# A change to a kernel

A Trainium2 kernel in raw Bass. Each change is traced through the code before it is run; then its result is given, and at the end why.

## The inputs

From the reference program:

~~~python
D_MODEL = 1024
BATCH = 1
SEQ = 256
DEPTH = 2
N_A_LAYERS = (DEPTH + 1) // 2
N_B_LAYERS = DEPTH // 2
DIFF_HEAD_DIM = 64
DIFF_V_DIM = 2 * DIFF_HEAD_DIM
DIFF_HEADS = D_MODEL // DIFF_V_DIM
MOBA_HEAD_DIM = 64
MOBA_HEADS = D_MODEL // MOBA_HEAD_DIM
MOBA_BLOCK = 256
MOBA_TOPK = 3
D_FF = 4 * D_MODEL
REL_BUCKETS = 32
REL_MAX_DIST = 128
REL_HEADS = 2 * DIFF_HEADS
Q_BLOCK = 128
DEEPNORM_ALPHA = (2 * DEPTH) ** 0.25
DEEPNORM_BETA = (8 * DEPTH) ** -0.25
LN_EPS = 1e-5
DEPTH_2 = 1
EPS = 1e-6
NEG_INF = -1e30
FORCE_SCORE = 1e9
ROPE_THETA = 500000.0
A_HEADS = 8
A_KV_HEADS = 2
A_HEAD_DIM = 64
A_ROPE_DIM = A_HEAD_DIM // 4
CMP_LEN = 32
CMP_STRIDE = 16
CMP_HIDDEN = 256
SLC_LEN = 64
SLC_TOPK = 16
WINDOW = 512
A_WIDTH = A_HEADS * A_HEAD_DIM
A_KV_WIDTH = A_KV_HEADS * A_HEAD_DIM
B_HEADS = 8
Q_LORA = 256
KV_LORA = 128
B_NOPE = 64
B_ROPE = 32
B_V = 64
B_QK = B_NOPE + B_ROPE
B_WIDTH = B_HEADS * B_V
MIX_WIDTH = A_WIDTH + B_WIDTH
IN_WIDTH = sum(IN_SIZES)
P_HEADS = 8
def setup_inputs(seed=0):
    out = dict(first_inputs(seed))
    for name, value in second_inputs(seed + 1).items():
        if name != "x":
            out[name + "_2"] = value
    return out
def setup_inputs(seed=0):
    import zlib
    import numpy as np
    out = dict(_drawn_inputs(seed))
    spreads = {}
    factors = {'lam_a': 8.0,
     'subln_a': 8.0,
     'norm1_gain_2': 3.508,
     'nsa_q_gain_2': 8.0,
     'nsa_kc_gain_2': 8.0,
     'nsa_ks_gain_2': 8.0,
     'nsa_kw_gain_2': 8.0,
     'mla_q_lora_gain_2': 8.0,
     'mla_kv_lora_gain_2': 6.851,
     'mla_q_gain_2': 8.0,
     'mla_k_gain_2': 8.0,
     'out_gain_a_2': 5.706,
     'out_gain_b_2': 5.029,
     'norm2_gain_2': 8.0,
     'peer_w_q_2': 5.319,
     'peer_sub_keys_2': 5.234,
     'peer_u_2': 5.833,
     'peer_v_2': 5.228}
    for name, (base, spread) in spreads.items():
        noise = np.random.default_rng([zlib.crc32(name.encode()), seed]).standard_normal(out[name].shape)
        drawn = base * np.exp(spread * noise) if base else spread * noise
        out[name] = __import__('jax').numpy.asarray(drawn.astype(out[name].dtype))
    for name, factor in factors.items():
        out[name] = (out[name] * factor).astype(out[name].dtype)
    return out
~~~

## The kernel

This version passes the check below. Parts that the changes do not touch are left out, as marked.

~~~python
from contextlib import ExitStack, contextmanager
import math
import numpy as np
import concourse.bass as bass
from concourse import mybir
F32 = mybir.dt.float32
F32R = mybir.dt.float32r
U32 = mybir.dt.uint32
I32 = mybir.dt.int32
ALU = mybir.AluOpType
ACT = mybir.ActivationFunctionType
X = mybir.AxisListType.X
P = 128
D = 1024
S = 256
NT = S // P
NB = D // P
HALF = 512
HEADS = 16
HD = 64
# ... lines 21 to 26 left out
BIG = 1e30
# ... lines 28 to 32 left out
QK = 96
# ... lines 34 to 54 left out
def shape_constants():
    t = np.arange(S)
    causal = np.where(t[None, :] > t[:, None], BIG, 0.0)
    causal = np.concatenate([causal[:P, :P], causal[P:, :]], axis=1)
    end = 16 * np.arange(N_CMP) + 31
    seen = end[None, :] <= t[:, None]
# ... lines 61 to 65 left out
    count = np.broadcast_to(np.arange(TOPK), (P, TOPK))
    return np.concatenate([np.eye(P), causal, cmp_mask.reshape(P, -1), row_seen, count],
                          axis=1).astype(np.float32)
CO_ID, CO_CAUSAL, CO_CMP, CO_SEEN, CO_COUNT, CO_END = np.cumsum(
    [0, P, 384, 2 * NT * 2 * N_CMP, NT, TOPK]).tolist()
LAST_GROUPS = (0, 4), (4, 8), (8, 10), (10, 12), (12, 14), (14, 15), (15, 16)
class Count:
    def __init__(self, engine):
        self.engine = engine
        self.seen, self.trip, self.per = {}, None, {}
    def skip(self, name, n=1):
        self.seen[name] = self.seen.get(name, 0) + n
    def take(self, name, n=1):
        self.skip(name, n)
        return self.seen[name] if self.trip is None else self.trip * self.per[name] + self.seen[name]
    @contextmanager
    def loop(self, trips, **per):
        before = dict(self.seen)
# ... lines 84 to 91 left out
def spread(ap, *dims):
    return bass.AP(ap.tensor, ap.offset, [list(ap.ap[0])] + [list(d) for d in dims])
# ... lines 94 to 97 left out
def build(nc, T, out):
    with ExitStack() as ctx:
        sems = {}
        def sem(name):
            if name not in sems:
                sems[name] = ctx.enter_context(nc.semaphore(name))
            return sems[name]
# ... lines 105 to 108 left out
        causal = const[:, CO_CAUSAL:CO_CMP]
# ... lines 110 to 115 left out
        with ExitStack() as over:
# ... lines 117 to 124 left out
            hT_low, hT_high = hT_both[:, 0, :, :], hT_both[:, 1, :, :]
            act_high = split("act_high", [P, 2, HALF])
        with ExitStack() as over:
            hT_low_qkv = split("hT_low_qkv", [P, NB, S])
# ... lines 129 to 182 left out
        ms_in, ms_out = piece(24 * NT), piece(24 * NT)
# ... lines 184 to 190 left out
        gain_mq, gain_mk, gain_cq, gain_ckv = piece(QK), piece(QK), piece(256), piece(128)
# ... lines 192 to 199 left out
        kcv = av[0:30, 5544:5672]
# ... lines 201 to 204 left out
        c_sco, v_blocks, kcT = au[:, 0:512], au[:, 1536:1792], au[:, 1792:1852]
        c_prob, c_probT = (qkT[:, n, :, :].rearrange("p a s -> p (a s)") for n in range(2))
        mk_sq = av[:, 6144:7680]
        mq = au[:, 2048:3584].rearrange("p (t h n) -> p t h n", t=NT, n=QK)
# ... lines 209 to 213 left out
        loraT = relu[:, :, :].rearrange("p a n -> p (a n)")[:, 0:768].rearrange("p (c s) -> p c s", c=3)
# ... lines 215 to 263 left out
        ps = [ctx.enter_context(nc.psum_tensor(f"ps{i}", [P, HALF], F32)) for i in range(4)]
# ... lines 265 to 268 left out
        def cols(w, at, n=256):
# ... lines 270 to 385 left out
        def _(pe):
# ... lines 387 to 414 left out
            def keep_turning(bank, n):
                for _ in range(n):
                    pe.transpose(ps[bank][:, 0:P], ident, ident)
# ... lines 418 to 431 left out
            def values():
# ... lines 433 to 448 left out
                count.skip("acc_ready", 4)
            def value_product(layer, c, k):
                last = product(ps[k][:, :], [x[:, c, (k // 2) * P:(k // 2) * P + P] for x in (hT_high, hT_low_qkv)],
# ... lines 452 to 456 left out
            def turn_tile(src, t):
                pe.wait_ge(sem("h_ready"), count.take("h_ready"))
                for c in range(NB):
                    last = pe.transpose(ps[4 + 2 * t + c // 4][:, (c % 4) * P:(c % 4 + 1) * P], src[:, t, c * P:(c + 1) * P],
                                        ident)
# ... lines 462 to 475 stand in the diff
                for c in range(4):
                    for k in (2, 3):
                        last = value_product(1, c, k)
                    if c:
                        last.then_inc(sem(("", "qk0_used", "w0_used", "w1_used")[c]), 1)
# ... lines 481 to 492 left out
            def scores(q, k, banks, rows_of=lambda m: slice(64 * m, 64 * m + 64)):
                for m in range(2):
                    pe.matmul(ps[banks[m]][:, 0:P], q(m)[:, 0:P], k(m)[:, 0:P], start=True, stop=True)
                for m in range(2):
                    pe.matmul(ps[banks[m]][:, P:384], q(m)[:, P:S], k(m)[:, 0:S], start=True, stop=True)\
                        .then_inc(sem("scores_ready"), 1)
# ... lines 499 to 621 left out
            def out_pair(j, between=lambda: None):
# ... lines 623 to 628 left out
                last.then_inc(sem(("w1_used", "w0_used")[j]), 1)
            def last_out_pairs(turned=True):
# ... lines 631 to 651 left out
                pe.sem_inc(sem("w1_used"), 1)
            def up(b, first=False, pair=1):
                for fb in range(2):
                    for c in range(NB):
# ... lines 656 to 660 left out
                        high, low = (x[:, at:at + P] for x in w_split[pair])
# ... lines 662 to 675 left out
            def down(b, first=False):
                pe.wait_ge(sem("act_ready"), count.take("act_ready"))
                for fb in range(2):
                    take_half(0, fb, 2 * b + 1)
                    for k in range(4):
                        last = down_product(b, fb, k, first)
                last.then_inc(sem("w0_used"), 1)
            def last_downs():
                pe.wait_ge(sem("act_ready"), count.take("act_ready"))
                for fb in range(2):
                    take_half(0, fb, 1)
                for k in range(2):
                    for fb in range(2):
                        down_product(0, fb, k)
                pe.wait_ge(sem("act_ready"), count.take("act_ready"))
                for fb in range(2):
                    take_half(1, fb, 3)
                for k in range(2):
                    for fb in range(2):
                        down_product(1, fb, k, final=True)
# ... lines 696 to 704 stand in the diff
                pe.sem_inc(sem("mlp_done"), 1)
            def mlp():
# ... lines 707 to 735 left out
            def key_scores(j, early=None):
# ... lines 737 to 740 left out
                else:
                    pe.wait_ge(sem("pq_ready"), count.take("pq_ready", 1 if early else 3))
# ... lines 743 to 892 left out
            def hybrid_attention():
                def in_product(c, k):
                    a = (k % 4) * HALF
                    z = min(a + HALF, C_END)
                    last = product(ps[k][:, 0:z - a], [x[:, c, (k // 4) * P:(k // 4) * P + P] for x in (hT_high, hT_low)],
# ... lines 898 to 901 left out
                def take_in(c, half):
                    name = w_in_names[c]
# ... lines 904 to 910 stand in the diff
                        turn_tile(h, 1)
# ... lines 912 to 917 stand in the diff
                    for n, k in enumerate((4, 5, 6, 7) if c < 3 else (0, 1, 4, 5, 2, 3, 6, 7)):
# ... lines 919 to 924 left out
                pe.sem_inc(sem("w1_used"), 1)
# ... lines 926 to 970 left out
                count.skip("qk0_landed", 16 * 8)
                count.skip("qk1_landed", 16 * 8)
# ... lines 973 to 985 left out
                                         start=(b == 0), stop=(b == 1))
# ... lines 987 to 993 stand in the diff
                pe.wait_ge(sem("nat_ready"), count.take("nat_ready"))
# ... lines 995 to 1020 left out
                units = [nsa_unit(branch, f) for branch in range(2) for f in range(4)] + [mla_unit(f) for f in range(4)]
                scores(units[0][0], units[0][1], (0, 1))
# ... lines 1023 to 1043 stand in the diff
                    for head in range(2):
                        for t in range(NT):
                            last = pe.transpose(ps[bank][0:QK, head * S + t * P:head * S + t * P + P],
                                                (mq, mk)[n // 4][:, t, 2 * (n % 4) + head, :], ident)
                    last.then_inc(sem("m_turned_a"), 1)
                pe.wait_ge(sem("c_out"), count.take("c_out", 2))
                for u in range(2, len(units) + 2):
# ... lines 1051 to 1060 stand in the diff
                        turn_out(0, 4)
                    if u == 13:
# ... lines 1063 to 1067 left out
                    weigh(u % 2, units[u - 2][2], HD)
# ... lines 1069 to 1093 left out
        def _(sc):
# ... lines 1095 to 1115 left out
            def split_high(slot, pair, free=None, width=2048, halves=range(2)):
                if 0 in halves:
                    sc.wait_ge(sem(f"raw{slot}_landed"), count.take(f"raw{slot}_landed", 16))
                if free:
                    sc.wait_ge(sem(free), count.take(free))
                for half in halves:
                    part = slice(half * D, min((half + 1) * D, width))
                    sc.activation(w_split[pair][0][:, part], ring[:, slot, part], ACT.Copy)\
                        .then_inc(sem("w_high"), 1)
# ... lines 1125 to 1144 left out
            def centred_squares(t):
                sc.wait_ge(sem("mean_known"), count.take("mean_known"))
# ... lines 1147 to 1161 left out
            def exps(b):
                for m in range(2):
                    for t, (a, z) in enumerate(((0, P), (P, 384))):
                        sc.wait_ge(sem("sco_ready"), count.take("sco_ready"))
                        sc.activation(prob[:, b, m, a:z], sco[:, b, m, a:z], ACT.Exp, bias=peak[:, b, m, t:t + 1],
                                      scale=-1.0, accum_out=total[:, b, m, t:t + 1]).then_inc(sem("probs_ready"), 1)
# ... lines 1168 to 1222 left out
            def mix_blocks():
# ... lines 1224 to 1228 left out
                exps(0)
                take_projection(1, 0)
                sc.wait_ge(sem("qk_split1"), count.take("qk_split1", 8))
                split_high(0, 1)
# ... lines 1233 to 1237 left out
                exps(1)
                take_turned_high(reverse=True, pairs=(1,))
                split_high(1, 3)
                split_high(2, 2, halves=(0,))
                take_mix(1, 4)
# ... lines 1243 to 1248 stand in the diff
                    take_turned_high()
# ... lines 1250 to 1259 left out
                else:
                    v_high(1, 0)
                    v_high(1, 1)
                    layer_norm(meanwhile=lambda: v_high(1, 2), by_tile=True)
                    v_high(1, 3, "w1_used")
# ... lines 1265 to 1288 left out
            def out_and_mlp(turned=False):
# ... lines 1290 to 1298 stand in the diff
                take_turned_high()
                split_high(2, 1, "w1_used")
                def step(b, more=True, first=False):
# ... lines 1302 to 1306 left out
                    if first:
                        split_high(2 * b + 1, 0)
                    elif more:
                        split_high(2 - 2 * b, 1)
                    sc.wait_ge(sem("act_squared"), count.take("act_squared"))
                    sc.activation(act_high[:, b, :], act_sq[:, b, :], ACT.Copy).then_inc(sem("act_high"), 1)
                    if more and not first:
                        split_high(2 * b + 1, 0, "w0_used")
# ... lines 1315 to 1430 left out
            def hybrid_attention():
                sc.wait_ge(sem("act_input_ready"), count.take("act_input_ready"))
                sc.activation(trig, reduced, ACT.Sin).then_inc(sem("trig_gates_ready"), 1)
                for k in range(4):
# ... lines 1435 to 1439 left out
                    sc.activation(sq[:, 1, a:z], ps[4 + k][:, 0:z - a], ACT.Square, scale=ms_out[:, 45:46])\
                        .then_inc(sem("sq_a"), 1)
# ... lines 1442 to 1451 left out
                for a, z in ((C_Q, C_KC), (C_KS, C_VW)):
                    sc.activation(sq[:, 0, a:z], proj[:, 0, a:z], ACT.Square).then_inc(sem("sq_a"), 1)
# ... lines 1454 to 1460 left out
                sc.activation(loraT[:, 2, :], ps[2][:, 0:S], ACT.Copy).then_inc(sem("loraT_ready"), 1)
# ... lines 1462 to 1467 left out
                def take_queries_of(t):
                    sc.wait_ge(sem("a_side_done"), count.take("a_side_done"))
                    q = mq[:, t, :, :].rearrange("p h n -> p (h n)")
                    sc.activation(q[:, 0:HALF], ps[4 + 2 * t][:, :], ACT.Copy)
                    sc.activation(q[:, HALF:768], ps[5 + 2 * t][:, 0:256], ACT.Copy).then_inc(sem("mq_a"), 1)
                def square_queries(t):
                    sc.wait_ge(sem("mq_a"), count.take("mq_a"))
                    sc.activation(flat_sco[:, 768 * t:768 * t + 768], mq[:, t, :, :].rearrange("p h n -> p (h n)"), ACT.Square)\
                        .then_inc(sem("sq_a"), 1)
                take_queries_of(0)
                square_queries(0)
# ... lines 1479 to 1485 stand in the diff
                    sc.activation(mk[:, t, :, HD:QK], spread(proj[:, t, C_KR:C_END], (0, MLA_HEADS), (1, 32)), ACT.Copy)\
                        .then_inc(sem("mkv_a"), 1)
# ... lines 1488 to 1500 left out
                for half in range(2):
                    last = sc.activation(kcT[half * HD:half * HD + HD, 30 * half:30 * half + 30],
# ... lines 1503 to 1511 stand in the diff
                    sc.activation((mqT, mkT)[n // 4][:, 2 * (n % 4):2 * (n % 4) + 2, :],
                                  ps[bank][0:QK, :].rearrange("p (h s) -> p h s", h=2), ACT.Copy).then_inc(sem("mT_a"), 1)
                def square_keys(t):
                    sc.wait_ge(sem("mkv_a"), count.take("mkv_a"))
                    sc.activation(mk_sq[:, 768 * t:768 * t + 768], mk[:, t, :, :].rearrange("p h n -> p (h n)"), ACT.Square)\
                        .then_inc(sem("sq_a"), 1)
# ... lines 1518 to 1536 stand in the diff
                        take_out(u - 12, u - 8)
# ... lines 1538 to 1548 left out
            count.skip("w0_used")
            count.skip("nat_ready", 3)
# ... lines 1551 to 1567 left out
        def _(po):
# ... lines 1569 to 1582 left out
            def power(dst, src, ready, done):
                po.wait_ge(sem(ready), count.take(ready))
                po.tensor_tensor(dst, src, neg_half[:, 0:src.shape[-1]] if len(src.shape) == 2 else neg_half, ALU.pow)\
                    .then_inc(sem(done), 1)
# ... lines 1587 to 1617 left out
            def rms(n, w):
                power(ms_out[:, n:n + w], ms_in[:, n:n + w], "ms_ready", "rms_ready")
# ... lines 1620 to 1632 left out
            po.memset(v_blocks, 0.0)
# ... lines 1634 to 1636 left out
            rms(24, 4)
            rms(12, 12)
            rms(0, 12)
# ... lines 1640 to 1647 stand in the diff
                po.wait_ge(sem("rope_step"), count.take("rope_step", 4))
# ... lines 1649 to 1656 stand in the diff
                po.sem_inc(sem("mqk_ready"), 1)
            def rotate_shared_key():
                po.tensor_tensor(spread(key_rope, (32, NT), (1, 32)), proj[:, :, C_KR:C_END],
                                 spread(gain_mk[:, HD:QK], (0, NT), (1, 32)), ALU.mult).then_inc(sem("rope_step"), 1)
                po.wait_ge(sem("rope_step"), count.take("rope_step"))
# ... lines 1662 to 1664 left out
            def scale_keys(t):
                at = 16 + 8 * t
                power(ms_out[:, at:at + 8], ms_in[:, at:at + 8], "ms_ready", "rope_step")
                po.wait_ge(sem("rope_step"), count.take("rope_step"))
                scale = ms_out[:, at:at + 8]
                po.tensor_tensor(mk[:, t, :, 0:HD], mk[:, t, :, 0:HD], spread(scale, (1, 8), (0, HD)), ALU.mult)\
                    .then_inc(sem("rope_step"), 1)
# ... lines 1672 to 1677 stand in the diff
                scale_keys(t)
            po.sem_inc(sem("mqk_ready"), 1)
            def half_rms(n):
                po.wait_ge(sem("squares_summed"), count.take("squares_summed"))
                po.tensor_scalar(ms_in[:, n:n + 1], sq_sum[:, n:n + 1], 1.0 / HALF, EPS, ALU.mult, ALU.add)\
                    .then_inc(sem("mean_ready"), 1)
                power(ms_out[:, n:n + 1], ms_in[:, n:n + 1], "mean_ready", "rms_ready")
            def row_rms(t):
# ... lines 1686 to 1688 left out
                po.tensor_scalar(ms_in[:, 4 + t:5 + t], sq_sum[:, t:t + 1], 1.0 / D, EPS, ALU.mult, ALU.add)\
                    .then_inc(sem("mean_ready"), 1)
                count.skip("mean_ready")
                power(ms_out[:, 4 + t:5 + t], ms_in[:, 4 + t:5 + t], "mean_ready", "rms_ready")
# ... lines 1693 to 1745 left out
        def _(ve):
            count = Count(ve)
            def then(ins):
                ins.then_inc(sem("v_chain"), 1)
                ve.wait_ge(sem("v_chain"), count.take("v_chain"))
# ... lines 1751 to 1760 left out
            def take_turned_low(low=hT_low, reverse=False, pairs=range(4)):
                for c in pairs:
# ... lines 1763 to 1765 left out
                    dst, src, high = low[:, part, :], ps[bank][:, :], hT_high[:, part, :].bitcast(F32)
# ... lines 1767 to 1772 left out
            def split_low(slot, pair, width=2048, halves=range(2)):
                for half in halves:
                    ve.wait_ge(sem("w_high"), count.take("w_high"))
                    part = slice(half * D, min((half + 1) * D, width))
# ... lines 1777 to 1784 stand in the diff
                                     hT_high[:, part, t * P:(t + 1) * P].bitcast(F32), ALU.subtract).then_inc(sem("hT_split"), 1)
            def v_low(layer, c):
                ve.wait_ge(sem("w_high"), count.take("w_high"))
                high, low = v_parts[layer][c]
                ve.tensor_tensor(low, ring[:, c // 2, (c % 2) * D:(c % 2 + 1) * D], high.bitcast(F32), ALU.subtract)\
                    .then_inc(sem(f"w{c % 2}_split"), 1)
# ... lines 1791 to 1794 left out
            def add_bias(b, banks, table):
                for m in range(2):
                    ve.wait_ge(sem("scores_ready"), count.take("scores_ready"))
                    for t, (a, z) in enumerate(((0, P), (P, 384))):
                        ve.tensor_tensor_reduce(sco[:, b, m, a:z], ps[banks[m]][:, a:z], table(m)[:, a:z], 1.0, 3e38,
                                                ALU.add, ALU.min, peak[:, b, m, t:t + 1]).then_inc(sem("sco_ready"), 1)
# ... lines 1801 to 1825 left out
            def mix_squares(b):
# ... lines 1827 to 1833 left out
                ve.sem_inc(sem("ms_ready"), 1)
            def mix_out(f, b):
                ve.wait_ge(sem("rms_ready"), count.take("rms_ready"))
# ... lines 1837 to 1840 left out
            def mix_blocks():
                for f in range(8):
# ... lines 1843 to 1855 left out
                    if f == 6:
                        split_low(0, 1)
                        take_turned_low(hT_low_qkv, reverse=True, pairs=(0,))
                take_turned_low(hT_low_qkv, reverse=True, pairs=(1,))
                split_low(1, 3)
                mix_squares(0)
                mix_out(6, 0)
                take_turned_low(hT_low_qkv, reverse=True, pairs=(2,))
                ve.wait_ge(sem("weighed"), count.take("weighed", 8))
                split_low(2, 2, halves=(0,))
# ... lines 1866 to 1871 stand in the diff
                for m in range(2):
# ... lines 1873 to 1879 left out
            def out_low(pairs):
                for c in pairs:
                    ve.wait_ge(sem("hT_high"), count.take("hT_high"))
                    part = slice(2 * c, 2 * c + 2)
                    ve.tensor_tensor(hT_low_qkv[:, part, :], natT[:, part, :], hT_high[:, part, :].bitcast(F32),
                                     ALU.subtract).then_inc(sem("hT_split"), 1)
            def plain_blocks():
                for f in range(8):
# ... lines 1888 to 1902 left out
                    if f == 6:
                        ve.sem_inc(sem("nat_ready"), 2)
                        split_low(0, 1)
                out_low((1,))
                split_low(1, 3)
# ... lines 1908 to 1912 left out
            def attention_layer(layer):
                v_low(layer, 0)
                if layer == 0:
                    take_turned_low(hT_low_qkv)
                    v_low(0, 1)
                    v_low(0, 2)
# ... lines 1919 to 1925 stand in the diff
                    v_low(layer, c)
# ... lines 1927 to 1933 left out
                count.skip("acc_ready", 2)
# ... lines 1935 to 1953 left out
            def mean(t):
                then(ve.tensor_scalar(neg_mean[:, t:t + 1], part_sum[:, 2 * t:2 * t + 1],
                                      part_sum[:, 2 * t + 1:2 * t + 2], -1.0 / D, ALU.add, ALU.mult))
                ve.sem_inc(sem("mean_known"), 1)
# ... lines 1958 to 1965 left out
            def layer_norm(s):
# ... lines 1967 to 1975 left out
                scale(s, 0).then_inc(sem("h_ready"), 1)
# ... lines 1977 to 1993 stand in the diff
            def out_and_mlp(s):
                if s == 0:
                    take_turned_low(hT_low_qkv, reverse=True, pairs=(3,))
# ... lines 1997 to 2003 stand in the diff
                split_low(2, 1)
                def step(b, more=True, first=False):
# ... lines 2006 to 2016 left out
                    if first:
                        split_low(2 * b + 1, 0)
# ... lines 2019 to 2030 left out
            def rms_of(src, at, width, n_cols=1):
# ... lines 2032 to 2035 left out
                ve.tensor_scalar(ms_in[:, at:at + n_cols], sq_sum[:, at:at + n_cols], 1.0 / width, EPS, ALU.mult,
                                 ALU.add).then_inc(sem("ms_ready"), 1)
            def wide_scale(t, gain):
                ve.wait_ge(sem("rms_ready"), count.take("rms_ready"))
# ... lines 2040 to 2042 left out
            def in_low(c, halves=range(2)):
                high, low = w_in_pairs[w_in_place[c]]
                for half in halves:
                    a, z = ((0, D), (D, C_END))[half]
                    ve.wait_ge(sem("w_high"), count.take("w_high"))
                    ve.scalar_tensor_tensor(out=low[:, a:z], in0=ring[:, c % 4, a:z], scalar=gain1_turned[:, c:c + 1],
                                            in1=high[:, a:z].bitcast(F32), op0=ALU.mult, op1=ALU.subtract)\
                        .then_inc(sem(w_in_names[c] + "_split"), 1)
# ... lines 2051 to 2076 left out
            def hybrid_attention():
                for k in range(4):
# ... lines 2079 to 2081 left out
                    if k == 0:
                        ve.wait_ge(sem("rms_ready"), count.take("rms_ready", 2))
# ... lines 2084 to 2087 left out
                ve.wait_ge(sem("sq_a"), count.take("sq_a", 4))
# ... lines 2089 to 2091 left out
                ve.tensor_scalar(ms_in[:, 26:28], sq_sum[:, 26:28], 1.0 / 128, EPS, ALU.mult, ALU.add)\
                    .then_inc(sem("ms_ready"), 1)
                def head_means(t):
# ... lines 2095 to 2098 left out
                    ve.tensor_scalar(ms_in[:, 12 * t:12 * t + 12], sq_sum[:, 12 * t:12 * t + 12], 1.0 / HD, EPS,
                                     ALU.mult, ALU.add).then_inc(sem("ms_ready"), 1)
                head_means(1)
                ve.wait_ge(sem("rms_ready"), count.take("rms_ready"))
# ... lines 2103 to 2110 left out
                ve.wait_ge(sem("sq_a"), count.take("sq_a", 2))
# ... lines 2112 to 2120 left out
                for t in (1, 0):
                    ve.wait_ge(sem("rms_ready"), count.take("rms_ready"))
# ... lines 2123 to 2129 left out
                def low_rank_mean(at, squares):
                    n = squares.shape[-1] // QK
                    ve.wait_ge(sem("sq_a"), count.take("sq_a"))
                    then(ve.tensor_reduce(sq_sum[:, at:at + n], squares.rearrange("p (g d) -> p g d", d=QK), X, ALU.add))
                    ve.tensor_scalar(ms_in[:, at:at + n], sq_sum[:, at:at + n], 1.0 / QK, EPS, ALU.mult, ALU.add)\
                        .then_inc(sem("ms_ready"), 1)
                ve.wait_ge(sem("kcv_done"), count.take("kcv_done"))
                then(ve.tensor_copy(kcv, ps[2][0:30, 0:P]))
                then(ve.tensor_tensor_reduce(kc_sq, kcv[:, 0:HD], kcv[:, 0:HD], 1.0, 0.0, ALU.mult, ALU.add,
                                             sq_sum[0:30, 32:33]))
                ve.tensor_scalar(var_eps[0:30, 0:1], sq_sum[0:30, 32:33], 1.0 / HD, EPS, ALU.mult, ALU.add)\
                    .then_inc(sem("kc_ms_ready"), 2)
                ve.wait_ge(sem("kc_rms_ready"), count.take("kc_rms_ready"))
                kc = kc_twice[:, 0:HD]
                then(ve.scalar_tensor_tensor(out=kc, in0=kcv[:, 0:HD], scalar=rstd[0:30, 0:1], in1=gain_kc[0:30, :],
                                             op0=ALU.mult, op1=ALU.mult))
                rope(spread(kc[:, 0:8], (0, 1), (0, 1), (1, 8)), spread(kc[:, 8:16], (0, 1), (0, 1), (1, 8)),
# ... lines 2147 to 2156 stand in the diff
                for t in range(NT):
                    last = ve.tensor_tensor(spread(c_sco[:, 256 * t:], (32, 8), (1, 30)),
# ... lines 2159 to 2163 left out
                add_bias(0, (0, 1), lambda m: causal)
                low_rank_mean(8, flat_sco[:, 768:1536])
# ... lines 2166 to 2168 left out
                then(ve.tensor_tensor(spread(c_share, (8, 2), (1, 8)), spread(c_share, (8, 2), (1, 8)),
                                      spread(row_seen, (1, 2), (0, 8)), ALU.mult))
# ... lines 2171 to 2188 stand in the diff
                    then(ve.reciprocal(share[:, b, :, :], total[:, b, :, :]))
                    f = u % 4
# ... lines 2191 to 2208 left out
                def out_scale(n):
                    half, t = divmod(n, NT)
                    ve.wait_ge(sem("rms_ready"), count.take("rms_ready"))
                    part = nat[:, t, half * HALF:(half + 1) * HALF]
                    ve.scalar_tensor_tensor(out=part, in0=part, scalar=ms_out[:, n:n + 1],
                                            in1=wide_gain[:, 1, half * HALF:(half + 1) * HALF], op0=ALU.mult,
                                            op1=ALU.mult).then_inc(sem("nat_ready"), 1)
# ... lines 2216 to 2233 stand in the diff
                out_scale(2)
# ... lines 2235 to 2237 left out
            def query_rms():
                ve.wait_ge(sem("peer_sq_done"), count.take("peer_sq_done"))
                ve.scalar_tensor_tensor(out=ms_in[:, 0:2], in0=ps[7][:, 0:2], scalar=1.0 / 256, in1=query_eps, op0=ALU.mult,
                                        op1=ALU.add).then_inc(sem("ms_ready"), 1)
# ... lines 2242 to 2245 left out
            def first_query_rms(t):
                ve.wait_ge(sem("peer_sq_done"), count.take("peer_sq_done"))
                ve.scalar_tensor_tensor(out=ms_in[:, t:t + 1], in0=ps[7][:, t:t + 1], scalar=1.0 / 256,
                                        in1=query_eps[:, t:t + 1], op0=ALU.mult, op1=ALU.add).then_inc(sem("ms_ready"), 1)
            def first_key_scores(t):
                ve.wait_ge(sem("rms_ready"), count.take("rms_ready"))
# ... lines 2252 to 2254 left out
            def first_eights(t):
                if t == 0:
                    ve.wait_ge(sem("rms_ready"), count.take("rms_ready"))
# ... lines 2258 to 2448 left out
            def row_scale(t):
                ve.wait_ge(sem("rms_ready"), count.take("rms_ready"))
                return ve.scalar_tensor_tensor(out=nat[:, t, :], in0=h[:, t, :], scalar=ms_out[:, 4 + t:5 + t],
                                               in1=wide_gain[:, 2, :], op0=ALU.mult, op1=ALU.mult)
            def peer():
# ... lines 2454 to 2461 left out
                ve.wait_ge(sem("rms_ready"), count.take("rms_ready"))
                ve.tensor_scalar(neg_top, top[:, 0:1], ms_out[:, 0:1], -1.0, ALU.mult, ALU.mult).then_inc(sem("top_ready"), 1)
# ... lines 2464 to 2491 left out
            ve.sem_inc(sem("nat_ready"), 1)
# ... lines 2493 to 2499 stand in the diff
            angles()
            for gain, scale in ((gain_q, -(HD ** -0.5)), (gain_mq, -(QK ** -0.5))):
                then(ve.tensor_scalar(gain, gain, scale, None, ALU.mult))
            then(ve.tensor_tensor(gain_mq[:, 0:HD], gain_mq[:, 0:HD], gain_mk[:, 0:HD], ALU.mult))
            for c in range(3, NB):
                in_low(c)
# ... lines 2506 to 2514 left out
    arrays.update(peer_uv=np.concatenate([peer_u, peer_v], axis=1),
                  peer_wq=np.ascontiguousarray(peer_w_q.reshape(NB, P, P_HEADS, 256).transpose(2, 1, 0, 3)
                                               .reshape(P_HEADS, P, 2048)))
# ... lines 2518 to 2520 left out
        both = np.stack([q, k]).reshape(2, NB, P, NB, P)
        return np.ascontiguousarray(both.transpose(3, 2, 0, 1, 4).reshape(NB, P, 2 * D))
    w_in_a, w_kv, w_q = arrays.pop("w_in_a")[0], arrays.pop("w_kv_shared"), arrays.pop("w_q_b")[0]
    arrays.update(v_a=by_chunk(w_in_a[:, 2 * D:]), qk_a=by_head_pair(w_in_a[:, :D], w_in_a[:, D:2 * D]),
                  v_b=by_chunk(w_kv[:, D:]), qk_b=by_head_pair(w_q, w_kv[:, :D]))
    arrays.update(const=shape_constants(), buckets=bucket_table(), freqs=rope_frequencies())
# ... lines 2527 to 2533 left out
~~~

## The check

Each version is built for the chip and then run in the instruction-level simulator with its race detector on. The run must end, and the outputs must be finite and agree with the reference within bounds. A version can fail by a data race, a semaphore race, a deadlock, NaN or inf, wrong values, a read of memory that it has not written, or a refusal by the build. The simulator fills memory that was never written with NaN and refuses most reads of bytes that still belong to an earlier tile.

## Change 1, to the kernel above

~~~diff
--- before.py
+++ after.py
@@ -462,14 +462,13 @@
                     if c % 4 == 3:
                         last.then_inc(sem("turned_s"), 1)
             def values_by_tile():
-                turn_tile(h, 0)
                 pe.wait_ge(sem("hT_split"), count.take("hT_split"))
                 for c in range(4):
+                    if c == 3:
+                        turn_tile(h, 1)
                     pe.wait_ge(sem(f"w{c % 2}_split"), count.take(f"w{c % 2}_split"))
                     if c % 2:
                         pe.sem_inc(sem(f"ring{c // 2}_used"), 1)
-                    if c == 3:
-                        turn_tile(h, 1)
                     for k in range(2):
                         value_product(1, c, k)
                 pe.wait_ge(sem("hT_split"), count.take("hT_split", 2))
@@ -696,9 +695,11 @@
                 for k in (2, 3):
                     for fb in range(2):
                         last = down_product(0, fb, k)
-                last.then_inc(sem("w0_used"), 1)
-                for k in (2, 3):
+                    if k == 3:
+                        last.then_inc(sem("w0_used"), 1)
                     for fb in range(2):
+                        if (k, fb) == (3, 1):
+                            turn_tile(h, 0)
                         down_product(1, fb, k, final=True)
                 pe.wait_ge(sem("acc_ready"), count.take("acc_ready", 4))
                 pe.sem_inc(sem("w1_used"), 1)
@@ -904,7 +905,6 @@
                     pe.wait_ge(sem(name + "_split"), count.take(name + "_split"))
                     if half:
                         pe.sem_inc(sem(f"ring{c % 4}_used"), 1)
-                turn_tile(h, 0)
                 pe.wait_ge(sem("hT_split"), count.take("hT_split"))
                 for c in range(3):
                     if c == 2:
@@ -912,6 +912,9 @@
                     for k in range(4):
                         if k % 2 == 0:
                             take_in(c, k // 2)
+                        if c == 0 and k == 2:
+                            count.skip("mean_known", 4 * NT - 1)
+                            pe.wait_ge(sem("mean_known"), count.take("mean_known"))
                         in_product(c, k)
                 pe.wait_ge(sem("hT_split"), count.take("hT_split", 3))
                 for c in range(NB):
@@ -987,7 +990,7 @@
                 last.then_inc(sem("kcv_done"), 1)
                 def key_values(t):
                     for n in range(2):
-                        last = pe.matmul(ps[6 + n][:, :], loraT[:, 2, t * P:(t + 1) * P],
+                        last = pe.matmul(ps[(6, 4)[t] + n][:, :], loraT[:, 2, t * P:(t + 1) * P],
                                          w_ukv[:, n * HALF:(n + 1) * HALF], start=True, stop=True)
                     last.then_inc(sem("a_side_done"), 1)
                 count.skip("a_side_done", 4)
@@ -1023,21 +1026,18 @@
                 pe.wait_ge(sem("mq_a"), count.take("mq_a"))
                 landed("qk1")
                 key_values(0)
-                scores(units[1][0], units[1][1], (4, 5))
-                keep_turning(3, 3)
                 pe.wait_ge(sem("c_prob_ready"), count.take("c_prob_ready"))
                 for n in range(4):
                     last = pe.transpose(ps[3][:, n * P:(n + 1) * P], c_prob[:, n * P:(n + 1) * P], ident)
                 last.then_inc(sem("c_turned_a"), 1)
-                keep_turning(2, 5)
+                key_values(1)
+                pe.wait_ge(sem("v_blocks_ready"), count.take("v_blocks_ready", 4))
                 pe.wait_ge(sem("c_probT_a"), count.take("c_probT_a"))
                 for t in range(NT):
                     for g in range(2):
                         last = pe.matmul(ps[2 + t][:, g * 256:(g + 1) * 256], c_probT[:, (2 * t + g) * P:(2 * t + g + 1) * P],
                                          v_blocks, start=True, stop=True)
                     last.then_inc(sem("c_weighed"), 1)
-                pe.wait_ge(sem("mkv_a"), count.take("mkv_a"))
-                key_values(1)
                 def turn_low_rank(n, bank):
                     if n % 4 == 0:
                         pe.wait_ge(sem("mqk_ready"), count.take("mqk_ready"))
@@ -1051,10 +1051,11 @@
                     turn_probs(u % 2)
                     if 8 <= u < 12:
                         pe.wait_ge(sem("mT_a"), count.take("mT_a"))
+                    if u == 2:
+                        pe.wait_ge(sem("mkv_a"), count.take("mkv_a", 2))
+                        scores(units[1][0], units[1][1], (4, 5))
                     if u < len(units):
                         scores(units[u][0], units[u][1], ((0, 1), (4, 5))[u % 2])
-                    if u == 2:
-                        pe.wait_ge(sem("mkv_a"), count.take("mkv_a"))
                     if 4 <= u < 8:
                         pe.wait_ge(sem("mT_a"), count.take("mT_a"))
                     if u == 12:
@@ -1243,6 +1244,7 @@
                 take_turned_high(reverse=True, pairs=(2,))
                 split_high(2, 2, halves=(1,))
                 take_weighed(1)
+                split_high(3, 1, "w1_used")
             def attention_layer(first=False):
                 if first:
                     v_high(0, 0)
@@ -1290,9 +1292,9 @@
                 if turned:
                     split_high(2, 2)
                     out_high((3,))
+                    split_high(3, 1, "w1_used")
                 else:
                     take_turned_high(reverse=True, pairs=(3,))
-                split_high(3, 1, "w1_used")
                 split_high(0, 3, "w0_used")
                 count.skip("acc_ready", 4)
                 layer_norm()
@@ -1479,7 +1481,7 @@
                 def take_key_values(t):
                     sc.wait_ge(sem("a_side_done"), count.take("a_side_done"))
                     for n in range(2):
-                        kv = ps[6 + n][:, :].rearrange("p (h n) -> p h n", n=P)
+                        kv = ps[(6, 4)[t] + n][:, :].rearrange("p (h n) -> p h n", n=P)
                         sc.activation(mk[:, t, 4 * n:4 * n + 4, 0:HD], kv[:, :, 0:HD], ACT.Copy)
                         sc.activation(val[:, t, n * 256:(n + 1) * 256].rearrange("p (h n) -> p h n", n=HD),
                                       kv[:, :, HD:P], ACT.Copy)
@@ -1503,9 +1505,6 @@
                                          ps[2][half * HD:half * HD + HD, P:P + 30], ACT.Copy)
                 last.then_inc(sem("kcT_ready"), 1)
                 take_queries_of(1)
-                sc.wait_ge(sem("kc_ms_ready"), count.take("kc_ms_ready"))
-                for n in range(4):
-                    sc.activation(v_blocks[32 * n:32 * n + 30, n * HD:(n + 1) * HD], kcv[:, HD:2 * HD], ACT.Copy)
                 square_queries(1)
                 def take_low_rank(n, bank):
                     sc.wait_ge(sem("m_turned_a"), count.take("m_turned_a"))
@@ -1518,19 +1517,19 @@
                 sc.activation(omap[:, 0, 0:1], ident[:, 0:1], ACT.Exp)
                 sc.wait_ge(sem("act_input_ready"), count.take("act_input_ready"))
                 sc.activation(c_prob, c_sco, ACT.Exp, scale=-1.0).then_inc(sem("c_prob_ready"), 1)
+                take_key_values(0)
                 sc.wait_ge(sem("c_turned_a"), count.take("c_turned_a"))
                 sc.activation(c_probT, ps[3][:, :], ACT.Copy).then_inc(sem("c_probT_a"), 1)
-                take_key_values(0)
                 exps(0)
-                square_keys(0)
                 take_key_values(1)
-                exps(1)
                 for u in range(2, 14):
                     take_probT()
+                    if u == 2:
+                        exps(1)
                     if u < 12:
                         exps(u % 2)
-                    if u == 2:
-                        square_keys(1)
+                    if u in (3, 4):
+                        square_keys(u - 3)
                     if u in (10, 11):
                         half_squares(u - 10)
                     if u in (12, 13):
@@ -1640,8 +1639,10 @@
             po.wait_ge(sem("kc_ms_ready"), count.take("kc_ms_ready"))
             po.tensor_tensor(rstd[0:30, 0:1], var_eps[0:30, 0:1], neg_half[0:30, 0:1], ALU.pow)\
                 .then_inc(sem("kc_rms_ready"), 1)
-            rms(0, 8)
-            rms(8, 8)
+            for n in range(4):
+                po.tensor_copy(v_blocks[32 * n:32 * n + 30, n * HD:(n + 1) * HD], kcv[:, HD:2 * HD])\
+                    .then_inc(sem("v_blocks_ready"), 1)
+            po.wait_ge(sem("v_blocks_ready"), count.take("v_blocks_ready", 4))
             def rotate(x1, x2, c, s, part):
                 for k, (u, v) in enumerate(((x1, c), (x2, s), (x2, c), (x1, s))):
                     po.tensor_tensor(part[k], u, v, ALU.mult).then_inc(sem("rope_step"), 1)
@@ -1649,8 +1650,17 @@
                 po.tensor_tensor(x1, part[0], part[1], ALU.subtract).then_inc(sem("rope_step"), 1)
                 po.tensor_tensor(x2, part[2], part[3], ALU.add).then_inc(sem("rope_step"), 1)
                 po.wait_ge(sem("rope_step"), count.take("rope_step", 2))
+            def gain_queries(t):
+                po.wait_ge(sem("sq_a"), count.take("sq_a"))
+                po.tensor_tensor(mq[:, t, :, :], mq[:, t, :, :], spread(gain_mq, (0, 8), (1, QK)), ALU.mult)\
+                    .then_inc(sem("rope_step"), 1)
+            def scale_queries(t):
+                power(ms_out[:, 8 * t:8 * t + 8], ms_in[:, 8 * t:8 * t + 8], "ms_ready", "rope_step")
+                po.wait_ge(sem("rope_step"), count.take("rope_step", 2))
+                po.tensor_tensor(mq[:, t, :, :], mq[:, t, :, :], spread(ms_out[:, 8 * t:8 * t + 8], (1, 8), (0, QK)), ALU.mult)\
+                    .then_inc(sem("rope_step"), 1)
+                po.wait_ge(sem("rope_step"), count.take("rope_step"))
             def rotate_queries():
-                po.wait_ge(sem("low_rank_scaled"), count.take("low_rank_scaled"))
                 rotate(mq[:, :, :, HD:HD + 16], mq[:, :, :, HD + 16:QK],
                        *(spread(part[:, 8:72], (24, NT), (0, MLA_HEADS), (1, 16)) for part in (cos, sin)),
                        [spread(rope_tmp[:, k, :], (MLA_HEADS * 16, NT), (16, MLA_HEADS), (1, 16)) for k in range(4)])
@@ -1672,6 +1682,10 @@
                 po.tensor_tensor(mk[:, t, :, HD:QK], spread(key_rope[:, 32 * t:32 * t + 32], (0, 8), (1, 32)),
                                  spread(scale, (1, 8), (0, 32)), ALU.mult).then_inc(sem("rope_step"), 1)
                 po.wait_ge(sem("rope_step"), count.take("rope_step", 2))
+            count.skip("sq_a", 6)
+            for t in range(NT):
+                gain_queries(t)
+                scale_queries(t)
             rotate_queries()
             rotate_shared_key()
             for t in range(NT):
@@ -1777,8 +1791,8 @@
                     ve.tensor_tensor(w_split[pair][1][:, part], ring[:, slot, part],
                                      w_split[pair][0][:, part].bitcast(F32), ALU.subtract)\
                         .then_inc(sem(f"w{pair % 2 if pair < 2 else 0}_split"), 1)
-            def take_tile_low(t, low=hT_low):
-                for n in range(2):
+            def take_tile_low(t, low=hT_low, parts=range(2)):
+                for n in parts:
                     ve.wait_ge(sem("hT_high"), count.take("hT_high"))
                     part = slice(4 * n, 4 * n + 4)
                     ve.tensor_tensor(low[:, part, t * P:(t + 1) * P], ps[4 + 2 * t + n][:, :].rearrange("p (c s) -> p c s", c=4),
@@ -1866,6 +1880,7 @@
                 mix_squares(1)
                 split_low(2, 2, halves=(1,))
                 mix_out(7, 1)
+                split_low(3, 1)
             def scale_probs(b):
                 ve.wait_ge(sem("probs_ready"), count.take("probs_ready", 4))
                 then(ve.reciprocal(share[:, b, :, :], total[:, b, :, :]))
@@ -1919,7 +1934,7 @@
                     v_low(0, 3)
                 else:
                     v_low(1, 1)
-                    layer_norm_by_tile(1, meanwhile=[lambda: take_tile_low(0, hT_low_qkv), lambda: v_low(1, 2)])
+                    layer_norm_by_tile(1, lambda parts: take_tile_low(0, hT_low_qkv, parts), late=lambda: v_low(1, 2))
                     v_low(1, 3)
                     take_tile_low(1, hT_low_qkv)
                 for c in range(4, NB):
@@ -1977,17 +1992,19 @@
                 centre(s, 1)
                 for k in range(2):
                     scale(s, 1, k * HALF, (k + 1) * HALF).then_inc(sem("h_ready"), 1)
-            def layer_norm_by_tile(s, meanwhile):
+            def layer_norm_by_tile(s, take_low, early=lambda: None, late=lambda: None):
                 residual(0, 0)
                 residual(0, 1)
                 mean(0)
                 centre(s, 0)
+                early()
                 scale(s, 0).then_inc(sem("h_ready"), 1)
                 residual(1, 0)
+                take_low((0,))
                 residual(1, 1)
                 mean(1)
-                for part in meanwhile:
-                    part()
+                take_low((1,))
+                late()
                 centre(s, 1)
                 then(scale(s, 1))
                 ve.sem_inc(sem("h_ready"), 1)
@@ -1997,7 +2014,7 @@
                 else:
                     split_low(2, 2)
                     out_low((3,))
-                split_low(3, 1)
+                    split_low(3, 1)
                 split_low(0, 3)
                 layer_norm(s)
                 take_turned_low()
@@ -2147,10 +2164,7 @@
                      spread(cos[0:30, 48:56], (0, 1), (0, 1), (1, 8)), spread(sin[0:30, 48:56], (0, 1), (0, 1), (1, 8)),
                      (1, 1, 8))
                 ve.tensor_copy(kc_twice[:, HD:P], kc).then_inc(sem("kc_ready"), 1)
-                def gain_queries(t):
-                    then(ve.tensor_tensor(mq[:, t, :, :], mq[:, t, :, :], spread(gain_mq, (0, 8), (1, QK)), ALU.mult))
                 low_rank_mean(0, flat_sco[:, 0:768])
-                gain_queries(0)
                 ve.wait_ge(sem("pool_cleared"), count.take("pool_cleared", 3))
                 ve.wait_ge(sem("c_scores_done"), count.take("c_scores_done"))
                 by_row = spread(c_sco, (32, 16), (1, 30))
@@ -2171,18 +2185,11 @@
                 ve.wait_ge(sem("trig_gates_ready"), count.take("trig_gates_ready"))
                 then(ve.tensor_tensor(spread(c_share, (8, 2), (1, 8)), spread(c_share, (8, 2), (1, 8)),
                                       spread(gates, (24, 2), (3, 8)), ALU.mult))
-                gain_queries(1)
                 for t in range(NT):
                     ve.wait_ge(sem("c_weighed"), count.take("c_weighed"))
                     ve.tensor_tensor(nat[:, t, 0:HALF].rearrange("p (h d) -> p h d", d=HD),
                                      ps[2 + t][:, :].rearrange("p (h d) -> p h d", d=HD),
                                      spread(c_share[:, 8 * t:8 * t + 8], (1, 8), (0, HD)), ALU.mult).then_inc(sem("c_out"), 1)
-                add_bias(1, (4, 5), lambda m: causal)
-                def scale_queries():
-                    ve.wait_ge(sem("rms_ready"), count.take("rms_ready", 2))
-                    queries = mq.rearrange("p t h n -> p (t h) n")
-                    ve.tensor_tensor(queries, queries, spread(ms_out[:, 0:16], (1, 16), (0, QK)), ALU.mult)\
-                        .then_inc(sem("low_rank_scaled"), 1)
                 ve.wait_ge(sem("c_out"), count.take("c_out", 2))
                 def share_of(u, b):
                     ve.wait_ge(sem("probs_ready"), count.take("probs_ready", 4))
@@ -2216,18 +2223,18 @@
                 for u in range(2, 14):
                     take_probT(u % 2)
                     share_of(u - 2, u % 2)
+                    if u == 2:
+                        add_bias(1, (4, 5), lambda m: causal)
                     if u < 12:
                         add_bias(u % 2, ((0, 1), (4, 5))[u % 2], lambda m: causal)
-                    if u == 2:
-                        scale_queries()
                     if u in (11, 12):
                         out_scale(u - 11)
                     if u < 13:
                         finish(u - 2, u % 2)
                     if u == 9:
                         ve.sem_inc(sem("norm_due"), 2)
-                    if u in (3, 4):
-                        low_rank_mean(16 + 8 * (u - 3), mk_sq[:, 768 * (u - 3):768 * (u - 3) + 768])
+                    if u in (4, 5):
+                        low_rank_mean(16 + 8 * (u - 4), mk_sq[:, 768 * (u - 4):768 * (u - 4) + 768])
                 for t in range(NT):
                     finish(11, 1, (t,))
                     ve.sem_inc(sem("norm_due"), 1)
@@ -2493,7 +2500,7 @@
             out_and_mlp(2)
             ve.wait_ge(sem("small_landed"), count.take("small_landed", 16 * N_SMALL))
             in_low(0)
-            layer_norm_by_tile(3, meanwhile=[lambda: in_low(1, (0,)), lambda: take_tile_low(0), lambda: in_low(1, (1,))])
+            layer_norm_by_tile(3, lambda parts: take_tile_low(0, parts=parts), early=lambda: in_low(1, (0,)), late=lambda: in_low(1, (1,)))
             ve.sem_inc(sem("norm_due"), 2)
             in_low(2)
             take_tile_low(1)
~~~

### Trace

1. Hunks in diff order.
 - PE `values_by_tile`: `turn_tile(h, 0)` removed; `turn_tile(h, 1)` moved ahead of the w1 wait.
 - PE `last_downs`: k=2,3 loops interleaved, `turn_tile(h, 0)` placed before the (3,1) product.
 - PE hybrid: first turn removed, `mean_known` wait added at c=0, k=2.
 - `key_values(1)` moved to ps[4], ps[5]; unit 1's scores moved to u=2; fillers dropped; `v_blocks_ready` wait added.
 - Scalar and vector: slot 3 / pair 1 split moved into `mix_blocks`; key values and squares reordered.
 - Pool: now fills `v_blocks` and gains and scales the queries.
 - Vector: `take_tile_low` by parts, `layer_norm_by_tile` reordered, query gain and scale removed, key means moved to u=4,5.

2. Does turning tile 0 inside `last_downs` hang? It waits `h_ready`, from `scale(s, 0)`, which needs `residual(0, 0)` and `residual(0, 1)`, hence the final k=0,1 products. Those are issued earlier. Tile 1's residuals follow the scale, so they may wait for product (3,1) behind the turn. Both callers lose exactly one turn and every mlp ends in one, so `h_ready` counts match. The turn writes ps[4], ps[5]; both `act_ready` waits precede it. The lines naming the `up` banks are left out.

3. `early=in_low(1, (0,))` now runs before `scale(s, 0)` and waits `w_high`. If scalar's split of input chunk 1 waited for the closing `w1_used` of `last_downs`, or stood behind `centred_squares(1)`, a cycle would form. Those scalar lines and `w_in_place` are left out; nothing printed shows such a wait. `w_high` order stays in_low(0), (1,first half), (1,second half).

4. PSUM under tile 1's residual: `hT_split` first fires after `take_low((0,))`, which precedes `residual(1, 1)`. In the hybrid, in_product k=0,1 writes ps[0], ps[1], already read before `h_ready`. k=2,3 would hit a bank still being read, and there the new wait stands: skip 4*2-1=7, take gives 8. Layer norms s=0..3 make two means each, so 8 is the last `mean(1)`, after `residual(1, 1)`. In `values_by_tile` only k=0,1 run until `hT_split` reaches 3, which needs tile 1's low part. Bank order holds.

5. `take_low((0,))` can write `hT_low_qkv[:, 0:4, 0:128]` while product (b=1, fb=1, k=3) still runs. `act_high` and `hT_low_qkv` are in two `over` stacks, so could they share bytes? With rows of 256 floats, the write covers columns 0–127 of each row: 0–127, 256–383, 512–639, 768–895. The pending product, with k//2 as its token tile, would read act_high[:,1,...] at 896–1023, the upper half of its row. At an offset that is a multiple of 256 the two are disjoint. `take_low((1,))` follows mean(1), after all products. The allocation lines are left out; no overlap is shown.

6. The slot 3 split: scalar `split_high(3, 1, "w1_used")` and vector `split_low(3, 1)` both follow the third split in `mix_blocks`. The `w_high` order remains 2-first, 2-second, 3, then 0. `w1_used` comes from `out_pair(0)`, whose index is j=0; that is pair 1's earlier slot. The turned pair 3 uses the separate `hT_high` semaphore. The plain path keeps its old place in both engines. No cycle appears in the printed lines.

7. Key values: `key_values(1)` writes ps[4], ps[5]; ps[5] last held query tile 0, which scalar's `take_queries_of(0)` read before its `mq_a`. The retained PE `mq_a` wait precedes. Scalar reads `(6, 4)[t] + n`, matching. At u=2 PE waits `mkv_a` by 2; take_key_values gives one per tile on its last copy, so the total is 2 and ps[4], ps[5] are free for unit 1. Vector then does add_bias(1), add_bias(0), and scalar exps(1), exps(0), matching the scores order. Scalar reaches key values 1 after `exps(0)`, which needs only vector's add_bias(0). The loop start needs `c_out`, from `c_weighed`, which needs scalar's c_probT, before exps(0). No loop of waits.

8. Compressed weigh: ps[3] is rewritten after `c_probT_a`, ps[2] after kcv and kcT were taken (c scores needed kcT). PE waits four `v_blocks_ready`; Pool makes four copies with one increment each. The source kcv is complete: its copy is chained before `kc_ms_ready`, which Pool waits on. Earlier zeros are Pool's own memset. Is the overwrite ordered after it? Pool's later power ops raise `rms_ready`, which vector waits on before raising `kc_ms_ready`. The copy moves from partitions 0–29 to 32n: the Trainium skill's GPSIMD page says ordinary work is split by core over its native 16 partitions, and gives no rule refusing different starts for SBUF operands. A shift by whole quadrants with SBUF operands stays a risk, not a shown refusal.

9. Pool query chain: `sq_a` rises 4 (ps[4+k] squares) plus 2 (tile 0), then 7 and 8 from `square_queries`. `count.skip("sq_a", 6)` makes the gains wait at 7 and 8, after scalar has read mq. Vector's own waits are 4, 2, then low_rank_mean, the same seventh. Can the norm see gained queries? No: the squares precede the gain. In scale_queries two rope_step increments (gain, power) are awaited before the in-place scale, then one more. The Trainium skill warns that consecutive Pool instructions are no barrier between cores; these waits stand between dependents anyway.

10. `ms_ready` order from vector: 28-column set, heads, mean 0, mean 8, then keys; Pool takes it in that order. `rms_ready` loses two increments (the removed rms calls) and vector loses a take of 2. `low_rank_scaled` loses both sides. `gain_mq` is prepared by vector before the chunk loop. `rotate_queries` follows the second scale's wait. Does vector's kc rope share scratch? It precedes the means Pool waits for, so it is ordered.

11. Keys: squares at scalar u=3,4, means at vector u=4,5, both after mkv_a of 2. `sq_a` values 9 and 10 are unchanged. Key turning needs the second `mqk_ready`; units 8–11 use the keys, with mT_a waits at 8–11 and query waits at 4–7. The exact turn call is left out. flat_sco half 1 is read by low_rank_mean(8) before add_bias(1).

12. Forecast: no printed line yields a fault. The riskiest new access is in_product k=2,3 over ps[2] and ps[3], closed by the `mean_known` wait at 8. Residual doubts are the hidden scalar order for `early` and the overlay in step 5. A pass is expected.

Verdict before the run: it passes the check (chance of passing: 73 in 100).

### Result

The version passed the check. It also gave the right result on a Trainium2 chip.

## Why change 1 passed

A near version failed with a data race:

~~~text
RaceCondition: Serialization hazard (Pool instruction with Q7 core 0 writing SBUF partitions 32-47 then Pool instruction with Q7 core 2 writing SBUF partitions 32-47): the earlier instruction is Pool instruction #86 and engine Pool is only synchronized with Pool instructions through #83 when the current instruction issues; two Q7 cores both reading, or both writing, the same 16 SBUF partitions at the same time can corrupt data and hang the Pool engine (seen on trn2 hardware). Make the Pool engine wait for the earlier instruction's completion before it issues the current one.
Earlier instruction:
[cut]
~~~

From that version to this one:

~~~diff
--- before.py
+++ after.py
@@ -1032,5 +1032,5 @@
                 last.then_inc(sem("c_turned_a"), 1)
                 key_values(1)
-                pe.wait_ge(sem("v_blocks_ready"), count.take("v_blocks_ready"))
+                pe.wait_ge(sem("v_blocks_ready"), count.take("v_blocks_ready", 4))
                 pe.wait_ge(sem("c_probT_a"), count.take("c_probT_a"))
                 for t in range(NT):
@@ -1641,6 +1641,7 @@
                 .then_inc(sem("kc_rms_ready"), 1)
             for n in range(4):
-                last = po.tensor_copy(v_blocks[32 * n:32 * n + 30, n * HD:(n + 1) * HD], kcv[:, HD:2 * HD])
-            last.then_inc(sem("v_blocks_ready"), 1)
+                po.tensor_copy(v_blocks[32 * n:32 * n + 30, n * HD:(n + 1) * HD], kcv[:, HD:2 * HD])\
+                    .then_inc(sem("v_blocks_ready"), 1)
+            po.wait_ge(sem("v_blocks_ready"), count.take("v_blocks_ready", 4))
             def rotate(x1, x2, c, s, part):
                 for k, (u, v) in enumerate(((x1, c), (x2, s), (x2, c), (x1, s))):
~~~

The easiest place to break was Pool's new fill of `v_blocks`. `po.tensor_copy(v_blocks[32 * n:32 * n + 30, ...` starts at partition 32n. Pool's cores are counted from the operand's start partition, so core 0 writes from partition 32 when n is 1. A following Pool instruction that starts at partition 0 reaches partitions 32-47 with core 2.

The near version put one increment on the last copy and had no Pool wait. Its message names core 0, then core 2, writing 32-47, with instruction #86 not yet synchronized. #86 is likely the n = 1 copy. The later one is likely the first `gain_queries` multiply over `mq`; the cut message does not name it.

The rule, from the message, is that Pool must wait for the earlier instruction before another core also reads, or also writes, the same 16 partitions; the message speaks of partitions, not of buffers. Here each copy increments `v_blocks_ready`, and `po.wait_ge(sem("v_blocks_ready"), count.take("v_blocks_ready", 4))` holds Pool until all four finish. The matmul side takes the same 4. A single increment on the last copy plus a Pool wait was not run.

Before the change these copies were `sc.activation` calls, so Pool's cores were not involved.

The trace in hindsight. The forecast was right, but the trace never cites Pool's own wait on `v_blocks_ready`, the line that decides the case; step 8 counts only the four increments against the PE wait.

Step 8 is false for the shifted output: "ordinary work is split by core over its native 16 partitions". That map is for start 0; with start 32, core 0 writes 32-47. Step 9 looks only at "dependents", while this hazard joins unrelated buffers. Step 10's "28-column set" is wrong: `rms(24, 4)` takes 4 columns, 24 to 27.

Steps 2, 3, 5, 6 and 11 lean partly on left-out lines. The pass settles, for this version, the doubts over `early`, the overlay in step 5 and the shifted start partition in step 8; the chip run also gave the right result.

To carry over. When Pool copies are given operands starting at a partition other than 0, count the Q7 cores from that start and check that Pool itself has a wait or an explicit drain for them before a later Pool instruction, with another core, reads the same 16 partitions that they read, or writes the same that they write, whatever the buffer.
